# A change to a kernel

A Trainium2 kernel in raw Bass. Each change is traced through the code before it is run; then its result is given, and at the end why.

## The inputs

From the reference program:

~~~python
D_MODEL = 2048
BATCH = 1
SEQ = 256
DEPTH = 1
CHUNK = 64
Q_BLOCK = 128
MIX_WIDTH = D_MODEL
ATTN_WIDTH = MIX_WIDTH // 2
RET_WIDTH = MIX_WIDTH - ATTN_WIDTH
ATTN_HEADS = 8
HEAD_DIM = ATTN_WIDTH // ATTN_HEADS
KV_HEADS = 2
KV_WIDTH = KV_HEADS * HEAD_DIM
IDX_HEADS = 16
IDX_DIM = 64
TOPK_MAX = 256
RET_HEADS = 8
RET_DK = RET_WIDTH // RET_HEADS
RET_DV = RET_WIDTH // RET_HEADS
ROT_BASE = 10000.0
N_GROUPS = 4
EXPERTS_PER_GROUP = 8
N_EXPERTS = N_GROUPS * EXPERTS_PER_GROUP
TOP_EXPERTS = 2
EXPERT_FF = D_MODEL // 4
EPS = 1e-6
IN_SPLITS = (ATTN_WIDTH, KV_WIDTH, KV_WIDTH,
             IDX_HEADS * IDX_DIM, IDX_DIM, IDX_HEADS,
             RET_WIDTH, RET_WIDTH, RET_WIDTH, RET_WIDTH)
IN_WIDTH = sum(IN_SPLITS)
kernel_name = "hybrid_dsa_retention_hmoe"
_drawn_inputs = setup_inputs
def setup_inputs(seed: int = 0) -> dict:
    key = jax.random.key(seed)
    ks = jax.random.split(key, 16)
    f32 = jnp.float32
    def nrm(k, shape, fan_in):
        return jax.random.normal(k, shape, f32) * (fan_in ** -0.5)
    def gain(k, shape):
        return 1.0 + 0.01 * jax.random.normal(k, shape, f32)
    return {
        "x": jax.random.normal(ks[0], (BATCH, SEQ, D_MODEL), f32),
        "norm1_g": gain(ks[1], (DEPTH, D_MODEL)),
        "w_in": nrm(ks[2], (DEPTH, D_MODEL, IN_WIDTH), D_MODEL),
        "q_norm_g": gain(ks[3], (DEPTH, HEAD_DIM)),
        "k_norm_g": gain(ks[4], (DEPTH, HEAD_DIM)),
        "idx_k_ln_w": gain(ks[5], (DEPTH, IDX_DIM)),
        "idx_k_ln_b": 0.01 * jax.random.normal(ks[6], (DEPTH, IDX_DIM), f32),
        "ret_norm_g": gain(ks[7], (DEPTH, RET_WIDTH)),
        "w_out": nrm(ks[8], (DEPTH, MIX_WIDTH, D_MODEL), MIX_WIDTH),
        "norm2_g": gain(ks[9], (DEPTH, D_MODEL)),
        "w_group": nrm(ks[10], (DEPTH, D_MODEL, N_GROUPS), D_MODEL),
        "w_router": nrm(ks[11], (DEPTH, N_GROUPS, D_MODEL, EXPERTS_PER_GROUP), D_MODEL),
        "w1": nrm(ks[12], (DEPTH, N_EXPERTS, D_MODEL, EXPERT_FF), D_MODEL),
        "w3": nrm(ks[13], (DEPTH, N_EXPERTS, D_MODEL, EXPERT_FF), D_MODEL),
        "w2": nrm(ks[14], (DEPTH, N_EXPERTS, EXPERT_FF, D_MODEL), EXPERT_FF),
    }
def setup_inputs(seed=0):
    import zlib
    import numpy as np
    out = dict(_drawn_inputs(seed))
    spreads = {}
    factors = {'q_norm_g': 5.297,
     'k_norm_g': 6.074,
     'idx_k_ln_b': 4.309,
     'ret_norm_g': 4.447,
     'norm2_g': 3.047}
    for name, (base, spread) in spreads.items():
        noise = np.random.default_rng([zlib.crc32(name.encode()), seed]).standard_normal(out[name].shape)
        drawn = base * np.exp(spread * noise) if base else spread * noise
        out[name] = __import__('jax').numpy.asarray(drawn.astype(out[name].dtype))
    for name, factor in factors.items():
        out[name] = (out[name] * factor).astype(out[name].dtype)
    return out
~~~

## The kernel

This version passes the check below. Parts that the changes do not touch are left out, as marked.

~~~python
import math
from contextlib import ExitStack
import numpy as np
import concourse.bass as bass
from concourse import mybir
F32 = mybir.dt.float32
F32R = mybir.dt.float32r
I32 = mybir.dt.int32
U32 = mybir.dt.uint32
ALU = mybir.AluOpType
ACT = mybir.ActivationFunctionType
AX = mybir.AxisListType.X
P = 128
SEQ, D = 256, 2048
TH = SEQ // P
C = D // P
CHUNK = 64
HEADS, HD, KV = 8, 128, 2
# ... lines 19 to 21 left out
EXPERTS, FF = 32, 512
J = FF // P
EPS = 1e-6
IN_WIDTH = 1024 + 256 + 256 + 1024 + 64 + 16 + 4 * 1024
AQ, AK, AV, IQ, IK, IW, RQ, RK, RV, RG = 0, 1024, 1280, 1536, 2560, 2624, 2640, 3664, 4688, 5712
NB = 512
IN_BLOCKS = ([(IQ, NB), (IQ + NB, 304), (IQ + NB + 304, 288)] + [(AQ, NB), (AQ + NB, NB), (AK, NB)]
             + [(RQ + i * NB, NB) for i in range(8)])
BLOCKS = len(IN_BLOCKS)
SLOTS = 32
TEAM = P // SLOTS
PAIRS = TEAM // 2
WIDE = FF // 2
TEAMS = EXPERTS // TEAM
PASSES = SEQ // SLOTS
SENT, HIDDEN, OFF = -3.0e38, -1.0e38, -1.0e30
BLOCK_UNITS = 8
UNITS_IN = BLOCK_UNITS * BLOCKS
OUT_BLOCKS = D // NB
OUT_ORDER = ([(nb, e) for half in range(2) for nb in range(2) for e in range(4 * half, 4 * half + 4)]
             + [(nb, e) for nb in range(2, OUT_BLOCKS) for e in range(BLOCK_UNITS)])
UNITS = UNITS_IN + len(OUT_ORDER)
FLAT_FREE = 65
OUT_DONE = [UNITS_IN + OUT_ORDER.index((nb, BLOCK_UNITS - 1)) + 1 for nb in range(OUT_BLOCKS)]
RAW = 4
SPLIT = 4
NARROW = UNITS - 16
X_COLS = [(0, 512), (512, 1024), (1024, 2048)]
X_PARTS = len(X_COLS)
X_TURNS = {0: (2, 3), 2: (4, 5), 3: (6, 7)}
RING, EXTRA = 8, 4
UP_CHUNKS, DOWN_CHUNKS = 4 * TEAM, 2 * TEAM
TEAM_CHUNKS = UP_CHUNKS + DOWN_CHUNKS
LAST_GROUP = TEAM_CHUNKS - TEAM
LAST_COLS = [(0, NB), (NB, NB), (2 * NB, NB), (3 * NB, WIDE), (3 * NB + WIDE, WIDE)]
LAST_PIECES = [(0, 2, 0, NB), (0, 2, NB, NB), (0, 2, 2 * NB, NB), (0, 1, 3 * NB, NB),
               (1, 1, 3 * NB, WIDE), (1, 1, 3 * NB + WIDE, WIDE)]
LAST_BANKS = (4, 5, 6, 7, 0)
LAST_SCATTER = (3, 2, 1)
STORES = [(0, 2 * NB, 2), (2 * NB, NB, 3), (3 * NB, WIDE, 4), (3 * NB + WIDE, WIDE, 5)]
IDENT, BEFORE, ONES, COS, SIN, REL, IOTA = 0, 128, 256, 384, 512, 640, 896
GID = IOTA + SEQ + 8
CONSTS = GID + EXPERTS
SSQ, RSTD, QKS, QKR, MU, VAR, M8, NEG, SUM, RCP, RETS, RETR, EPS_AT, SSQ2, RSTD2, SLOT_RSTD = (
    0, 2, 4, 24, 44, 48, 52, 68, 84, 100, 116, 132, 148, 150, 158, 160)
LOG_GAMMA = [math.log1p(-2.0 ** (-5 - h)) for h in range(HEADS)]
def first_slot(k):
    return (4, 5, 0, 1, 6, 7, 2, 3)[k]
def chunk_slot(k):
    return k % RING
def first_parts(k):
    return {0: 2, 1: 2, 4: 2, 5: 2, **{RING + EXTRA + i: (4, 4, 2, 2)[i] for i in range(4)}}.get(k, 1)
FIRST_FILLS = [sum(first_parts(k) for k in (*range(RING), *range(RING + EXTRA, TEAM_CHUNKS))
                   if (first_slot(k) if k < RING else k % RING) == slot) for slot in range(RING)]
def fills(slot):
    return 3 if slot % 2 == 0 else 1
def first_landed(k):
    earlier = (*range(RING), *range(RING + EXTRA, k + 1))
    return 16 * sum(first_parts(i) for i in earlier if (first_slot(i) if i < RING else i % RING) == chunk_slot(k))
def chunk_landed(k):
    slot = chunk_slot(k)
    before = k // RING if slot % 2 == 0 else 0
    return 16 * (FIRST_FILLS[slot] - fills(slot) + before + 1)
def build(nc, x, norm1_g, w_in, q_norm_g, k_norm_g, idx_k_ln_w, idx_k_ln_b, ret_norm_g, w_out,
          norm2_g, w_group, w_router, w1, w3, w2, consts, out):
    ctx = ExitStack()
    with ctx:
        def sb(name, shape, dt=F32):
            return ctx.enter_context(nc.sbuf_tensor(name, shape, dt))
        def sem(name):
            return ctx.enter_context(nc.semaphore(name))
        base = (nc.sbuf_base + 31) // 32 * 32
        ring = sb("ring", [P, RING, 4096])
        def under_ring(name, at, n, dt=F32, parts=P):
            return nc.alloc_sbuf_tensor_at(name, [parts, n], dt, offset=base + 4 * at)
        FLAT = TH * IN_WIDTH
        flat = under_ring("flat", 0, FLAT)
# ... lines 99 to 113 left out
        xs = sb("xs", [P, TH, D])
# ... lines 115 to 124 left out
        ps = ctx.enter_context(nc.psum_tensor("ps", [P, 8, 512], F32))
        proj = flat[:, :].rearrange("p (t n) -> p t n", t=TH)
        ident = const[:, IDENT:IDENT + P]
        before = const[:, BEFORE:BEFORE + P]
# ... lines 129 to 133 left out
        xs_flat = xs[:, :, :].rearrange("p t n -> p (t n)")
# ... lines 135 to 156 left out
        def zhi(c, n=1):
            at = c % 8 // 2 * 1024 + c % 2 * SEQ
            return zT_half[c // 8][:, at:at + n * SEQ]
        def zlo(c, n=1):
            at = c % 8 // 2 * 1024 + 512 + c % 2 * SEQ
            return zT_half[c // 8][:, at:at + n * SEQ]
        def x2_block(th, nb):
            return xs[:, th, nb * NB:(nb + 1) * NB].rearrange("p (i c) -> p c i", c=C)
# ... lines 165 to 171 left out
        GATES = EXPERTS + GROUPS
# ... lines 173 to 186 left out
        y_sb = side_buf[:, 0:2048]
# ... lines 188 to 193 left out
        def hm_lhsT(m, j):
            at = SLOTS * (2 * (m % 2) + j // 2)
            return hm_T[:, 2 * (m // 2) + j % 2, at:at + SLOTS]
        out_t = out.rearrange("b (t p) d -> p (b t) d", p=P)
# ... lines 198 to 210 left out
        stored = sem("stored")
        ring_used, first_part_used = sem("ring_used"), sem("first_part_used")
        first_gathered, first_evacuated = sem("first_gathered"), sem("first_evacuated")
        raw_first, ones_set = sem("raw_first"), sem("ones_set")
        raw_landed = [sem(f"raw_landed{i}") for i in range(RAW)]
        hi_done, lo_done = sem("hi_done"), sem("lo_done")
        unit_used = sem("unit_used")
        z_turned = sem("z_turned")
        zT_hi_done, zT_lo_done = sem("zT_hi_done"), sem("zT_lo_done")
        zT_by_act, zT_by_dve = sem("zT_by_act"), sem("zT_by_dve")
        warmed, ssq_done, root_done, rstd_ready = sem("warmed"), sem("ssq_done"), sem("root_done"), sem("rstd_ready")
        evacuated = sem("evacuated")
        qk_ssq, qk_root, qk_done = sem("qk_ssq"), sem("qk_root"), sem("qk_done")
        qk_squared, qk_scaled = sem("qk_squared"), sem("qk_scaled")
        ik_var, ik_root = sem("ik_var"), sem("ik_root")
        eps_set = sem("eps_set")
        index_ready, rotated = sem("index_ready"), sem("rotated")
        bank_full, act_freed, dve_freed = sem("bank_full"), sem("act_freed"), sem("dve_freed")
        relu_read = sem("relu_read")
        scored, exp_done, prob_ready = sem("scored"), sem("exp_done"), sem("prob_ready")
        decay_ready, inner_ready = sem("decay_ready"), sem("inner_ready")
        ret_ssq, ret_root, ret_ready = sem("ret_ssq"), sem("ret_root"), sem("ret_ready")
        x2_done, first_half_done = sem("x2_done"), sem("first_half_done")
        ret_read, mix_hi, mix_lo, rt_hi = sem("ret_read"), sem("mix_hi"), sem("mix_lo"), sem("rt_hi")
        zT_copied, last_zT_copied, router_laid = sem("zT_copied"), sem("last_zT_copied"), sem("router_laid")
        logits_done, logits_turned, turned_read = sem("logits_done"), sem("logits_turned"), sem("turned_read")
        bias_ready, g_expd, e_expd = sem("bias_ready"), sem("g_expd"), sem("e_expd")
        slot_rstd_ready, acc_ready = sem("slot_rstd_ready"), sem("acc_ready")
        sel_ready, ranks_done, flag_ready = sem("sel_ready"), sem("ranks_done"), sem("flag_ready")
        totals_done = sem("totals_done")
        pick_ready, gather_done, h_e_ready = sem("pick_ready"), sem("gather_done"), sem("h_e_ready")
        gate_ready, gate_turned, gate_T_ready = sem("gate_ready"), sem("gate_turned"), sem("gate_T_ready")
        silu_done, hm_ready, hm_turned, hm_T_ready = (
            sem("silu_done"), sem("hm_ready"), sem("hm_turned"), sem("hm_T_ready"))
# ... lines 245 to 250 stand in the diff
        units = [(th, pair) for th in range(TH) for pair in range(HEADS // 2)]
        def s(*us):
            return [("s", u, "dve") for u in us]
        def a(kind, *what):
            return [(kind, w, "act") for w in what]
        uses = a("gr", 0) + a("ik", 0) + a("iq", 0, 1, 2, 3)
        uses += a("dots", *[(0, jj, par) for jj in range(2) for par in range(2)])
        uses += a("dots", *[(1, jj, par) for jj in range(4) for par in range(2)])
        uses += a("ak", 0) + a("aq", 0, 1, 2, 3) + s(0, 1) + a("pt", 0, 1) + s(2, 3)
        uses += a("o", 0, 1) + a("pt", 2, 3) + a("o", 2, 3) + s(4, 5) + a("pt", 4, 5) + s(6, 7)
        uses += a("o", 4, 5) + a("pt", 6, 7) + a("o", 6, 7)
        uses += a("rq", 0, 1, 2, 3) + a("rk", 0, 1, 2, 3)
        uses += [("rs", hh, "inner") for hh in range(HEADS)] + a("ro", 0, 1, 2, 3)
        uses += [("rt", k, "dve") for k in range(4)]
        number = {(kind, what): n for n, (kind, what, _) in enumerate(uses)}
        rt_turned = number[("rt", 3)] + 1
        def freed(n):
            who = uses[n][2]
            signal = {"act": act_freed, "dve": dve_freed, "inner": inner_ready}[who]
            return signal, sum(1 for w in uses[:n + 1] if w[2] == who)
        def bank(kind, what):
            return ps[:, 4 + number[(kind, what)] % 4, :]
        def first_bank(c):
            return (2, 3, 7)[c % 3]
        def zT_part(nb, th):
            return zT[:, nb % 2, :, th * P:(th + 1) * P]
        def block_cols(pos):
            return IN_BLOCKS[pos]
        def unit(u):
            if u >= UNITS_IN:
                nb, e = OUT_ORDER[u - UNITS_IN]
                return BLOCKS + nb, (2 * e, 2 * e + 1), NB
            pos, e = u // BLOCK_UNITS, u % BLOCK_UNITS
# ... lines 284 to 286 left out
        def split(part, u):
            at = part[split_slot(u) // 2] + split_slot(u) % 2 * 1024
            return w_split[:, at:at + 2 * unit(u)[2]]
        def raw(u):
            n = 2 * unit(u)[2]
            at = u // 2 % RAW * 2048 + u % 2 * n
            return raw_buf[:, at:at + n]
        def width(th):
# ... lines 295 to 297 left out
        def _(sp):
            def load_x(i):
                a, b = X_COLS[i]
                sp.dma_start(xs[:, :, a:b], x_t[:, :, a:b]).then_inc(x_in[i], 16)
# ... lines 302 to 329 left out
            def load_residual_place(cols):
                src = w1_v[2, :, 0:4096].rearrange("p (t n) -> p t n", t=TH)
                sp.dma_start(xs[:, :, cols], src[:, :, cols]).then_inc(extra_landed[0], 16)
# ... lines 333 to 337 left out
            for q in range(UNITS // 2):
# ... lines 339 to 358 left out
                if q == UNITS // 2 - 1:
# ... lines 360 to 362 left out
                    load_residual_place(slice(0, D // 2))
                if q >= RAW:
                    sp.wait_ge(lo_done, 2 * (q - RAW) + 2)
                at = raw_buf[:, q % RAW * 2048:(q % RAW + 1) * 2048]
                if 2 * q >= UNITS_IN:
                    nb, e = OUT_ORDER[2 * q - UNITS_IN]
                    src, c, col, n = w_out_v, 2 * e, nb * NB, NB
# ... lines 370 to 372 left out
                if q == 0:
                    sp.dma_start(at[:, 0:2 * n].rearrange("p (c n) -> p c n", c=2),
                                 src[:, c:c + 2, col:col + n]).then_inc(raw_first, 16)
                    sp.dma_start(at[:, 2 * n:4 * n].rearrange("p (c n) -> p c n", c=2),
                                 src[:, c + 2:c + 4, col:col + n]).then_inc(raw_landed[0], 16)
                else:
                    sp.dma_start(at[:, 0:4 * n].rearrange("p (c n) -> p c n", c=4),
                                 src[:, c:c + 4, col:col + n]).then_inc(raw_landed[q % RAW], 16)
                if q + 1 < X_PARTS:
                    load_x(q + 1)
                if q == FLAT_FREE:
                    sp.wait_ge(bank_full, rt_turned)
                if FLAT_FREE <= q < FLAT_FREE + 4:
                    load_first((2, 3, 6, 7)[q - FLAT_FREE])
            def matrices(it, number):
                for k in range(0, UP_CHUNKS, 2):
                    sp.wait_ge(ring_used, it * TEAM_CHUNKS + (k + 1 - RING + 1))
                    load_matrix(k, number)
            def team(it, number):
                matrices(it, number)
                for k in range(UP_CHUNKS, TEAM_CHUNKS):
                    sp.wait_ge(ring_used, it * TEAM_CHUNKS + (k - RING + 1))
                    load(k, number)
            def last_team(it):
                matrices(it, TEAMS - 1)
                for j in range(2):
                    for m in range(TEAM):
                        k = UP_CHUNKS + m
                        if j == 0:
                            sp.wait_ge(ring_used, it * TEAM_CHUNKS + (k - RING + 1))
                        row = slice(j * D, (j + 1) * D)
                        sp.dma_start(ring[:, chunk_slot(k), row],
                                     w2_v[(TEAMS - 1) * TEAM + m, 0, :, row]).then_inc(row_in[j], 16)
                for i, (j, rows, at, width) in enumerate(LAST_PIECES):
                    for m in range(TEAM):
                        k = LAST_GROUP + m
                        if i == 0:
                            sp.wait_ge(ring_used, it * TEAM_CHUNKS + (k - RING + 1))
                        src = w2_v[(TEAMS - 1) * TEAM + m, 1].rearrange("p (s n) -> p s n", s=2)
                        dst = ring[:, chunk_slot(k), :].rearrange("p (s n) -> p s n", s=2)
                        cols = slice(at, at + width)
                        sp.dma_start(dst[:, j:j + rows, cols], src[:, j:j + rows, cols]).then_inc(piece_in[i], 16)
                for at, width, parts in STORES:
                    sp.wait_ge(last_added, TH * parts)
                    cols = slice(at, at + width)
                    sp.dma_start(out_t[:, :, cols], xs[:, :, cols]).then_inc(stored, 16)
            sp.wait_ge(lo_done, UNITS - 6)
            load_first_half(0, 0)
            sp.wait_ge(unit_used, UNITS - 6)
            load_first_half(4, 0)
            sp.wait_ge(lo_done, UNITS - 4)
            load_first_half(0, 1)
            sp.wait_ge(unit_used, UNITS - 4)
            load_first_half(4, 1)
            sp.wait_ge(z_done, 2 * 3)
            sp.wait_ge(z_turned, 8 + 2 * 3)
            load_residual_place(slice(D // 2, 3 * NB))
            sp.wait_ge(lo_done, UNITS - 2)
            load_first_half(1, 0)
            sp.wait_ge(unit_used, UNITS - 2)
            load_first_half(5, 0)
            sp.wait_ge(lo_done, UNITS)
            load_first_half(1, 1)
            sp.wait_ge(unit_used, UNITS)
            load_first_half(5, 1)
            load_first_half(10, 0)
            sp.wait_ge(z_turned, 8 + 2 * OUT_BLOCKS)
            sp.wait_ge(z_done, 2 * OUT_BLOCKS)
            load_residual_place(slice(3 * NB, D))
            sp.wait_ge(logits_done, TH)
            load_first_half(10, 1)
            for first, a, b, parts, whole in ((0, 0, 1024, 1, 0), (0, 1024, 2048, 2, 0), (0, 2048, 3072, 3, 0),
                                              (0, 3072, 4096, 3, 2), (2, 0, 2048, 4, 2), (2, 2048, 4096, 4, 4)):
                sp.wait_ge(first_part_used, parts)
                if whole:
                    sp.wait_ge(ring_used, whole)
                for k in (RING + EXTRA + first, RING + EXTRA + first + 1):
                    load_part(k, a, b, ring[:, chunk_slot(k), :], landed[chunk_slot(k)])
            for k in range(RING + EXTRA + 4, TEAM_CHUNKS):
                sp.wait_ge(ring_used, k - RING + 1 if k >= 2 * RING + EXTRA else k - RING - EXTRA + 1)
                load(k, 0)
            with sp.Fori(1, TEAMS - 1) as it:
                team(it, it)
            sp.wait_ge(flag_ready, 1)
            over = sp.value_load(flag[0:1, 0:1], min_val=0, max_val=1)
            with sp.If(over > 0):
                team(TEAMS - 1, TEAMS - 1)
                with sp.Fori(1, PASSES - 1) as pass_:
                    with sp.Fori(0, TEAMS) as number:
                        team(pass_ * TEAMS + number, number)
                with sp.Fori(0, TEAMS - 1) as number:
                    team(number + (PASSES - 1) * TEAMS, number)
                last_team(PASSES * TEAMS - 1)
            with sp.Else():
                last_team(TEAMS - 1)
            sp.wait_ge(stored, 16 * len(STORES))
        @block.gpsimd
        def _(pool):
            pool.wait_ge(gains_in, 64)
            for th in range(TH):
                pool.wait_ge(qk_scaled, th + 1)
                a_q = proj[:, th, AQ:AK].rearrange("p (h d) -> p h d", d=HD)
                a_k = proj[:, th, AK:AV].rearrange("p (h d) -> p h d", d=HD)
                pool.tensor_tensor(a_q, a_q, gain_q.unsqueeze(1).broadcast_to([P, HEADS, HD]), ALU.mult)
                pool.tensor_tensor(a_k, a_k, gain_k.unsqueeze(1).broadcast_to([P, KV, HD]), ALU.mult).then_inc(qk_done, 1)
            n = 0
            pool.wait_ge(const_in, 16)
            for part, blocks in ((RQ, 8), (RK, 10)):
                pool.wait_ge(evacuated, 2 * blocks)
                for th in range(TH):
                    v = proj[:, th, part:part + 1024].rearrange("p (h a d) -> p h a d", h=HEADS, a=2)
                    cos = const[:, COS + th * 64:COS + th * 64 + 64].unsqueeze(1).broadcast_to([P, HEADS, 64])
                    sin = const[:, SIN + th * 64:SIN + th * 64 + 64].unsqueeze(1).broadcast_to([P, HEADS, 64])
                    pool.tensor_tensor(rot[:, 0], v[:, :, 0, :], cos, ALU.mult)
                    pool.tensor_tensor(rot[:, 1], v[:, :, 1, :], sin, ALU.mult)
                    pool.tensor_tensor(rot[:, 2], v[:, :, 0, :], sin, ALU.mult)
                    pool.tensor_tensor(rot[:, 3], v[:, :, 1, :], cos, ALU.mult).then_inc(pool_order, 1)
                    n += 1
                    pool.wait_ge(pool_order, n)
                    pool.tensor_tensor(v[:, :, 0, :], rot[:, 0], rot[:, 1], ALU.subtract)
                    pool.tensor_tensor(v[:, :, 1, :], rot[:, 2], rot[:, 3], ALU.add).then_inc(rotated, 1)
                    pool.wait_ge(rotated, n)
            for nb in range(OUT_BLOCKS):
                for th in range(TH):
                    pool.wait_ge(x2_done, 2 * nb + th + 1)
                    pool.tensor_copy(z_block(th, nb), x2_block(th, nb)).then_inc(z_done, 1)
            pool.wait_ge(z_done, 2 * OUT_BLOCKS)
            pool.wait_ge(ring_used, 3 * TEAM)
            for nb in range(OUT_BLOCKS):
                for th in range(TH):
                    pool.tensor_copy(x2_block(th, nb), z_block(th, nb)).then_inc(acc_ready, 1)
        @block.scalar
        def _(act):
# ... lines 506 to 511 left out
            nc.scalar.copy(g_col[:, :], ps[:, 2, 0:C]).then_inc(g_ready, 1)
# ... lines 513 to 518 left out
            def square_x(th):
                nc.scalar.activation((half_buf, idx_buf)[th][:, :], xs[:, th, :], ACT.Square,
                                     accum_out=st[:, SSQ + th:SSQ + th + 1]).then_inc(ssq_done, 1)
            def round_unit(u):
# ... lines 523 to 530 left out
                nc.scalar.copy(split(W_HI, u), raw(u)).then_inc(hi_done, 1)
# ... lines 532 to 538 left out
            def take(kind, what, dst, extra=None, func=None):
# ... lines 540 to 544 left out
                if func is None:
                    nc.scalar.copy(dst, src).then_inc(act_freed, 1)
# ... lines 547 to 554 left out
            def exps(*us):
                for u in us:
                    th = units[u][0]
                    act.wait_ge(scored, u + 1)
                    for b in range(2):
                        p_u = prob[:, u % 4, b, 0:width(th)]
# ... lines 561 to 563 left out
            def take_pt(*us):
                for u in us:
                    if u >= 2:
                        act.wait_ge(bank_full, number[("o", u - 2)] + 1)
                    take("pt", u, p_t[u % 2][:, 0:2 * width(units[u][0])])
            def take_o(*us):
                for u in us:
                    th, pr = units[u]
                    act.wait_ge(bank_full, number[("o", u)] + 1)
                    nc.scalar.copy(mixedT(2 * pr, 2).rearrange("p (h t) -> p h t", h=2)[:, :, th * P:(th + 1) * P],
# ... lines 574 to 580 left out
            def square_x2(nb):
                for th in range(TH):
                    act.wait_ge(x2_done, 2 * nb + th + 1)
                    i = 2 * nb + th
                    if nb < OUT_BLOCKS - 2:
                        src, dst = xs[:, th, nb * NB:(nb + 1) * NB], half_buf[:, nb * 1024:nb * 1024 + NB]
                    else:
                        act.wait_ge(z_done, 2 * nb + th + 1)
                        src = z_block(th, nb)
                        dst = side_buf[:, 4096:4096 + NB].rearrange("p (c i) -> p c i", c=C)
# ... lines 591 to 593 left out
            def copy_zT(nb):
                for th in range(TH):
                    act.wait_ge(z_turned, 8 + 2 * nb + th + 1)
                    turned = ps[:, 6 + th, :].rearrange("p (c t) -> p c t", c=4)
                    if nb < OUT_BLOCKS - 1:
                        nc.scalar.copy(zT_part(nb, th), turned).then_inc(zT_copied, 1)
                    else:
                        for i in range(2):
                            nc.scalar.copy(zT_part(nb, th)[:, 2 * i:2 * i + 2, :],
                                           turned[:, 2 * i:2 * i + 2, :]).then_inc(last_zT_copied, 1)
            for u in range(UNITS):
# ... lines 605 to 613 left out
                if u == 7:
                    act.wait_ge(ssq_done, TH)
                    act.wait_ge(warmed, 1)
                    norm_root(st[:, RSTD:RSTD + TH], st[:, SSQ:SSQ + TH], D, root_done)
# ... lines 618 to 683 left out
                if u in (107, 109):
                    for k in range(u - 107, u - 105):
# ... lines 686 to 690 left out
                        nc.scalar.copy(proj[:, :, RQ + col:RQ + col + 2 * HD].rearrange("p t (h d) -> p h t d", h=2),
                                       o).then_inc(act_freed, 1)
                if u == UNITS_IN - 1:
                    for i in range(4):
                        act.wait_ge(act_freed, freed(number[("o", 7)])[1])
                        act.wait_ge(unit_used, UNITS_IN - 4)
                        nc.scalar.copy(zhi(2 * i, 2), mixedT(2 * i, 2)).then_inc(mix_hi, 1)
# ... lines 698 to 713 left out
            nc.scalar.copy(turned_logits, ps[:, 5, 128:128 + SEQ]).then_inc(turned_read, 1)
# ... lines 715 to 720 left out
            norm_root(st[:, RSTD2:RSTD2 + TH], st[:, RSTD2:RSTD2 + TH], D, root_done)
# ... lines 722 to 738 left out
            for th in range(TH):
                nc.scalar.activation(g_exp[:, th, :], g_in[:, th, :], ACT.Exp, bias=small[:, th, 0:1],
                                     accum_out=small[:, th, 1:2]).then_inc(g_expd, 1)
            for th in range(TH):
                nc.scalar.activation(small[:, th, 3:4], top8[:, th, 1, 1:2], ACT.Exp, bias=small[:, th, 2:3],
                                     scale=st[:, RSTD2 + th:RSTD2 + th + 1]).then_inc(e_expd, 1)
            gathered(0, (2, 3))
            def slot_rstd(it):
                act.wait_ge(gather_done, it * 4 + 4)
                nc.scalar.copy(st[:, SLOT_RSTD:SLOT_RSTD + PAIRS], ps[:, 7, 0:PAIRS]).then_inc(slot_rstd_ready, 1)
            slot_rstd(0)
            def activate(it):
                act.wait_ge(slot_rstd_ready, it + 1)
                act.wait_ge(ring_used, it * TEAM_CHUNKS + UP_CHUNKS)
                for a in range(PAIRS):
                    cols = slice(a * WIDE, (a + 1) * WIDE)
                    nc.scalar.activation(e_sb[:, cols], ps[:, 0, cols], ACT.Silu,
                                         scale=st[:, SLOT_RSTD + a:SLOT_RSTD + a + 1]).then_inc(silu_done, 1)
            def turned(it, more=True):
                act.wait_ge(hm_turned, it + 1)
                if more:
                    slot_rstd(it + 1)
                nc.scalar.copy(hm_T.rearrange("p j s -> p (j s)"), ps[:, 2, :]).then_inc(hm_T_ready, 1)
                act.wait_ge(gate_turned, it + 2)
                nc.scalar.copy(gate_T, ps[:, 3, 0:2 * P]).then_inc(gate_T_ready, 1)
            def team(it):
                activate(it)
                gathered(it + 1)
                turned(it)
                act.wait_ge(ring_used, it * TEAM_CHUNKS + TEAM_CHUNKS)
                for n in range(4):
                    nc.scalar.copy(y_sb[:, n * NB:(n + 1) * NB], ps[:, 4 + n, :]).then_inc(y_ready, 1)
            def last_team(it):
                activate(it)
# ... lines 773 to 780 stand in the diff
            over = act.value_load(flag[0:1, 0:1], min_val=0, max_val=1)
            with act.If(over > 0):
                with act.Fori(TEAMS - 1, PASSES * TEAMS - 1) as it:
                    team(it)
                last_team(PASSES * TEAMS - 1)
            with act.Else():
                last_team(TEAMS - 1)
        @block.vector
        def _(v):
            order = [0]
            def ordered(ins):
                order[0] += 1
                ins.then_inc(dve_order, 1)
                v.wait_ge(dve_order, order[0])
            V = nc.vector
            V.memset(half_buf[:, 0:NB], 1.0).then_inc(ones_set, 1)
            V.memset(st[:, EPS_AT:EPS_AT + 1], EPS).then_inc(eps_set, 1)
            v.wait_ge(g_ready, 1)
            def rest_z(k):
                v.wait_ge(zT_hi_done, 2 * k + 2)
                for c in (2 * k, 2 * k + 1):
                    V.scalar_tensor_tensor(zlo(c), ps[:, 4 + k % 4, c % 2 * 256:(c % 2 + 1) * 256],
                                           g_col[:, c:c + 1], zhi(c).bitcast(F32), ALU.mult, ALU.subtract).then_inc(zT_lo_done, 1)
            def rest_unit(u):
                v.wait_ge(hi_done, u + 1)
                V.tensor_tensor(split(W_LO, u), raw(u), split(W_HI, u).bitcast(F32), ALU.subtract).then_inc(lo_done, 1)
            ik = proj[:, :, IK:IK + ID]
            iw = proj[:, :, IW:IW + IH]
            heads = HEADS + KV
            def centre_ik():
                v.wait_ge(evacuated, 6)
                ordered(V.tensor_reduce(st[:, MU:MU + 2], ik, AX, ALU.add))
                ordered(V.tensor_scalar(st[:, MU:MU + 2], st[:, MU:MU + 2], 1.0 / ID, None, ALU.mult))
                ordered(V.tensor_tensor(ik, ik, st[:, MU:MU + 2].unsqueeze(2).broadcast_to([P, TH, ID]), ALU.subtract))
# ... lines 815 to 833 left out
            def qk_scale(th):
# ... lines 835 to 837 left out
                part = proj[:, th, AQ:AV].rearrange("p (h d) -> p h d", d=HD)
                r = st[:, QKR + heads * th:QKR + heads * (th + 1)]
                V.tensor_tensor(part, part, r.unsqueeze(2).broadcast_to([P, heads, HD]), ALU.mult).then_inc(qk_scaled, 1)
            dots = [(th, jj, par) for th, jn in ((0, 2), (1, 4)) for jj in range(jn) for par in range(2)]
            def index_scores(*ns):
                for n in ns:
                    th, jj, par = dots[n]
                    w, per = width(th), NB // width(th)
# ... lines 846 to 855 left out
            def hide():
                for th in range(TH):
                    w = width(th)
                    last = V.memset(score[0:CHUNK, th, w - CHUNK:w], HIDDEN)
                ordered(last)
            def choose(rounds):
                for _ in range(rounds):
                    for th in range(TH):
                        last = V.max(st[:, M8 + 8 * th:M8 + 8 * th + 8], score[:, th, 0:width(th)])
                    ordered(last)
                    for th in range(TH):
                        sc = score[:, th, 0:width(th)]
                        last = V.match_replace(sc, st[:, M8 + 8 * th:M8 + 8 * th + 8], sc, SENT)
                    ordered(last)
            def mask():
                for th in range(TH):
                    w = width(th)
                    last = V.tensor_scalar(bias[:, th, 0:w], score[:, th, 0:w], SENT, OFF, ALU.is_gt, ALU.mult)
                ordered(last)
            def scores(*us):
                for u in us:
                    th = units[u][0]
                    w = width(th)
# ... lines 879 to 889 left out
            def probs(*us):
                for u in us:
                    w = width(units[u][0])
# ... lines 893 to 934 left out
            def add_mixed(nb, th):
                xo = xs[:, th, nb * NB:(nb + 1) * NB]
                V.tensor_tensor(xo, xo, ps[:, 2 * (nb % 2) + th, :], ALU.add).then_inc(x2_done, 1)
            def router_weights():
                v.wait_ge(router_in, 80)
                v.wait_ge(g2_in, 32)
                for c0, part in gates_parts:
                    n = part.shape[1]
                    g2 = g2_gate[:, c0:c0 + n].unsqueeze(2)
                    for g in range(GROUPS):
                        V.tensor_tensor(part[:, :, g * 8:g * 8 + 8],
                                        stage_r[:, g].rearrange("p (c n) -> p c n", c=C)[:, c0:c0 + n],
                                        g2.broadcast_to([P, n, PER_GROUP]), ALU.mult)
                    V.tensor_tensor(part[:, :, EXPERTS:GATES], stage_g.rearrange("p (c n) -> p c n", c=C)[:, c0:c0 + n],
# ... lines 949 to 1085 left out
            for th in range(TH):
                n = mark(V.scalar_tensor_tensor(comb[:, th, :], oh[:, th, 1, :], small[:, th, 6:7], comb[:, th, :],
                                                ALU.mult, ALU.add))
            v.wait_ge(dve_order, n)
            v.sem_inc(added, 16)
            v.sem_inc(scattered, 8)
            v.sem_inc(y_ready, 4)
            v.sem_inc(gate_turned, 1)
            v.sem_inc(gate_T_ready, 1)
            def team(it, more=True, scattering=True):
                v.wait_ge(gate_turned, it + 1)
                i, col = slots(posm, it)
                V.tensor_tensor(gate_p, col, i, ALU.is_equal).then_inc(pick_step, 1)
                v.wait_ge(pick_step, it + 1)
                V.tensor_tensor(gate_p, gate_p, slots(comb, it)[1], ALU.mult).then_inc(gate_ready, 1)
                v.wait_ge(gather_done, it * 4 + 4)
                if more:
                    pick_tokens(it + 1)
                if scattering:
                    add_scattered(it)
                for a in range(PAIRS):
                    cols = slice(a * WIDE, (a + 1) * WIDE)
                    v.wait_ge(silu_done, it * PAIRS + (a + 1))
                    last = V.scalar_tensor_tensor(hm[:, cols].rearrange("p (s q) -> p s q", s=2),
                                                  ps[:, 1, cols].rearrange("p (q s) -> p s q", s=2),
                                                  st[:, SLOT_RSTD + a:SLOT_RSTD + a + 1],
                                                  e_sb[:, cols].rearrange("p (q s) -> p s q", s=2), ALU.mult, ALU.mult)
                last.then_inc(hm_ready, 1)
            def add_scattered(it):
                for s in range(8):
                    v.wait_ge(scattered, it * 8 + (s + 1))
                    th, n = s // 4, s % 4
                    xo = xs[:, th, n * NB:(n + 1) * NB]
# ... lines 1119 to 1127 stand in the diff
            v.wait_ge(acc_ready, 2 * OUT_BLOCKS)
            with v.Fori(1, TEAMS - 1) as it:
                team(it)
            v.wait_ge(flag_ready, 1)
            over = v.value_load(flag[0:1, 0:1], min_val=0, max_val=1)
            with v.If(over > 0):
                with v.Fori(TEAMS - 1, PASSES * TEAMS - 1) as it:
                    team(it)
                last_team(PASSES * TEAMS - 1)
            with v.Else():
                last_team(TEAMS - 1)
        @block.tensor
        def _(pe):
            mm = nc.tensor.matmul
            def turn_x(k):
                part = next(i for i, (a, b) in enumerate(X_COLS) if 2 * k * P < b)
                pe.wait_ge(x_in[part], 16)
                if k >= 4:
                    pe.wait_ge(zT_lo_done, 2 * (k - 4) + 2)
                for c in (2 * k, 2 * k + 1):
                    for th in range(TH):
                        at = (2 * (c % 2) + th) * P
                        last = nc.tensor.transpose(ps[:, 4 + k % 4, at:at + P], xs[:, th, c * P:(c + 1) * P], ident)
                last.then_inc(z_turned, 1)
            pe.wait_ge(ones_set, 1)
            for n in (NB, NB, NB // 2):
                mm(ps[:, 6, 0:n], half_buf[:, 0:P], half_buf[:, 0:n], start=True, stop=True)
            pe.wait_ge(ident_in, 16)
            pe.wait_ge(g1_in, 16)
            nc.tensor.transpose(ps[:, 2, 0:C], g_rows[:, :], const[0:C, IDENT:IDENT + C]).then_inc(g_turned, 1)
            turn_x(0)
            turn_x(1)
            for n in (NB, NB // 2):
                mm(ps[:, 3, 0:n], half_buf[:, 0:P], half_buf[:, 0:n], start=True, stop=True)
            def project_first():
                n = unit(0)[2]
                wh, wl = ([split(w, 0)[:, c * n:(c + 1) * n] for c in range(2)] for w in (W_HI, W_LO))
                part = [(c, th, slice(th * P, (th + 1) * P)) for c in range(2) for th in range(TH)]
                pe.wait_ge(zT_hi_done, 2)
                pe.wait_ge(hi_done, 1)
                for c, th, t in part:
                    mm(ps[:, th, 0:n], zhi(c)[:, t], wh[c], start=(c == 0), stop=False)
                pe.wait_ge(zT_lo_done, 2)
                for c, th, t in part:
                    mm(ps[:, th, 0:n], zlo(c)[:, t], wh[c], start=False, stop=False)
                pe.wait_ge(lo_done, 1)
                for c, th, t in part:
                    last = mm(ps[:, th, 0:n], zhi(c)[:, t], wl[c], start=False, stop=False)
                last.then_inc(unit_used, 1)
            def project(u):
# ... lines 1178 to 1199 left out
                for c, th in order:
# ... lines 1201 to 1204 left out
                    t = slice(th * P, (th + 1) * P)
# ... lines 1206 to 1222 left out
            def head_pair(part, k):
                return [proj[:, th, part + hh * HD:part + (hh + 1) * HD] for hh in (2 * k, 2 * k + 1) for th in range(TH)]
            def dots(th, *jjs):
                w = width(th)
                per = NB // w
                for jj in jjs:
                    pe.wait_ge(*freed(number[("iq", (per * jj + per - 1) // 2)]))
                    banks = [fill("dots", (th, jj, par)) for par in range(2)]
                    for i in range(per):
                        for par in range(2):
                            rows = slice(ID * par, ID * par + ID)
# ... lines 1234 to 1236 left out
            def scores(*us):
                for u in us:
# ... lines 1239 to 1241 left out
                    for k in range(2):
                        last = mm(b[:, k * 256:k * 256 + width(th)], aqT[:, 2 * pr + k, th * P:(th + 1) * P],
                                  akT[:, pr // 2, 0:width(th)], start=True, stop=True)
# ... lines 1245 to 1282 left out
            def turn_z2(nb):
                for th in range(TH):
# ... lines 1285 to 1287 left out
                    for cc in range(4):
                        rows = xs[:, th, nb * NB:(nb + 1) * NB].rearrange("p (q c) -> p c q", c=4)[:, cc, :]
                        last = nc.tensor.transpose(ps[:, 6 + th, cc * P:(cc + 1) * P], rows, ident)
                    last.then_inc(z_turned, 1)
            def gates(c):
                c0, part = gates_parts[c >= gates_parts[1][0]]
                return part[:, c - c0, :]
            def gates_wide(c):
                at = COS + c * GATES
                return const[:, at:at + 64]
# ... lines 1298 to 1398 left out
            for _ in range(2):
                mm(ps[:, 0, :], ident, const[:, 0:NB], start=True, stop=True)
# ... lines 1401 to 1405 left out
            def gather(g, j):
                if j == 3:
                    pe.wait_ge(rstd_ready, 3)
                    for m in range(TEAM):
                        for h in range(2):
                            part = slice(SLOTS * (2 * (m % 2) + h), SLOTS * (2 * (m % 2) + h + 1))
                            for th in range(TH):
                                mm(ps[part, 7, m // 2:m // 2 + 1], pick_p[:, th, m, :], st[:, RSTD2 + th:RSTD2 + th + 1],
# ... lines 1414 to 1432 left out
            def scatter(it):
                pe.wait_ge(y_ready, it * 4 + 4)
                pe.wait_ge(gate_T_ready, it + 1)
                for s in range(8):
# ... lines 1437 to 1439 left out
                    mm(ps[:, 3 - s % 2, :], gate_T[:, th * P:(th + 1) * P], y_sb[:, n * NB:(n + 1) * NB],
# ... lines 1441 to 1453 left out
            def up(it, pair, up, half, here=None, chunks=range(8)):
# ... lines 1455 to 1460 left out
                for cc in chunks:
# ... lines 1462 to 1466 left out
                    for m in range(2):
                        slots = slice(SLOTS * (2 * pair + m), SLOTS * (2 * pair + m + 1))
                        for h in range(2):
                            part = slice(SLOTS * (2 * m + h), SLOTS * (2 * m + h + 1))
                            last = mm(ps[part, up, pair * WIDE:(pair + 1) * WIDE], h_e[:, c, slots],
                                      w[m][:, cc * NB + h * WIDE:cc * NB + (h + 1) * WIDE],
# ... lines 1473 to 1500 left out
            def down(it, halves):
                for half in halves:
                    ks = [UP_CHUNKS + TEAM * half + m for m in range(TEAM)]
                    w = [landed_now(it, k) for k in ks]
                    for j in (2 * half, 2 * half + 1):
                        for n in range(4):
                            for m in range(TEAM):
                                part = slice(SLOTS * m, SLOTS * (m + 1))
                                last = mm(ps[part, 4 + n, :], hm_lhsT(m, j),
                                          w[m][:, j % 2 * D + n * NB:j % 2 * D + (n + 1) * NB],
# ... lines 1511 to 1537 left out
                turn_hm(it)
                pe.wait_ge(h_e_ready, it * 4 + 8)
                turn_gate(it)
                pe.wait_ge(hm_T_ready, it + 1)
                down(it, range(2))
            def last_row(j):
                pe.wait_ge(row_in[j], 16 * TEAM)
                for (col, width), bank in zip(LAST_COLS, LAST_BANKS):
                    for m in range(TEAM):
                        at = j * D + col
                        mm(ps[SLOTS * m:SLOTS * (m + 1), bank, 0:width], hm_lhsT(m, j),
                           ring[:, chunk_slot(UP_CHUNKS + m), at:at + width], start=(j == 0), stop=False)
            def last_begin(it):
                turn_hm(it)
                turn_gate(it)
                pe.wait_ge(hm_T_ready, it + 1)
                last_row(0)
                pe.wait_ge(gate_T_ready, it + 2)
            def last_end():
                last_row(1)
                def piece(i):
                    j0, rows, first, whole = LAST_PIECES[i]
                    pe.wait_ge(piece_in[i], 16 * TEAM)
                    for (col, width), bank in zip(LAST_COLS, LAST_BANKS):
                        if not first <= col < first + whole:
                            continue
                        for j in range(j0, j0 + rows):
                            for m in range(TEAM):
                                at = j * D + col
                                last = mm(ps[SLOTS * m:SLOTS * (m + 1), bank, 0:width], hm_lhsT(m, 2 + j),
                                          ring[:, chunk_slot(LAST_GROUP + m), at:at + width],
                                          start=False, stop=(j == 1))
                        if j0 + rows == 2:
                            last.then_inc(y_whole, 1)
# ... lines 1572 to 1577 stand in the diff
                            pe.wait_ge(last_added, s - 2)
                        mm(ps[:, LAST_SCATTER[s % 3], 0:width], gate_T[:, th * P:(th + 1) * P], y_sb[:, at:at + width],
                           start=True, stop=True).then_inc(scattered, 1)
                piece(0)
                scatter_cols(0)
                piece(1)
                scatter_cols(1)
                piece(2)
                piece(3)
                scatter_cols(2)
                piece(4)
                piece(5)
                scatter_cols(3)
                scatter_cols(4)
            first_team()
            with pe.Fori(0, TEAMS - 1) as it:
                turn_over(it)
            pe.wait_ge(flag_ready, 1)
            over = pe.value_load(flag[0:1, 0:1], min_val=0, max_val=1)
            with pe.If(over < 1):
                last_begin(TEAMS - 1)
            with pe.Else():
                with pe.Fori(TEAMS - 1, PASSES * TEAMS - 1) as it:
                    turn_over(it)
                last_begin(PASSES * TEAMS - 1)
            last_end()
def constants():
    t = np.zeros((P, CONSTS), np.float32)
    p = np.arange(P)
    t[:, IDENT:IDENT + P] = np.eye(P)
    t[:, BEFORE:BEFORE + P] = p[:, None] < p[None, :]
    t[:, ONES:ONES + P] = 1.0
    inv = np.float32(1.0) / (np.float32(10000.0) ** np.linspace(0.0, 1.0, HD // 2, dtype=np.float32))
    ang = (np.arange(SEQ, dtype=np.float32)[:, None] * inv[None, :]).astype(np.float32)
    for th in range(TH):
# ... lines 1613 to 1622 left out
def kernel(**inputs):
# ... lines 1624 to 1629 left out
    out = nc.dram_tensor("out_dram", [1, SEQ, D], F32, kind="ExternalOutput").ap()
# ... lines 1631 to 1633 left out
~~~

## The check

Each version is built for the chip and then run in the instruction-level simulator with its race detector on. The run must end, and the outputs must be finite and agree with the reference within bounds. A version can fail by a data race, a semaphore race, a deadlock, NaN or inf, wrong values, a read of memory that it has not written, or a refusal by the build. The simulator fills memory that was never written with NaN and refuses most reads of bytes that still belong to an earlier tile.

## Change 1, to the kernel above

~~~diff
--- before.py
+++ after.py
@@ -245,6 +245,7 @@
         y_ready, scattered, added = sem("y_ready"), sem("scattered"), sem("added")
         row_in = [sem(f"row_in{j}") for j in range(2)]
         last_y_ready, last_added = sem("last_y_ready"), sem("last_added")
+        last_y_second = sem("last_y_second")
         y_whole, piece_in = sem("y_whole"), [sem(f"piece_in{i}") for i in range(len(LAST_PIECES))]
         pick_step = sem("pick_step")
         dve_order, act_order, pool_order = sem("dve_order"), sem("act_order"), sem("pool_order")
@@ -773,8 +774,9 @@
                 turned(it, more=False)
                 for i, (at, width) in enumerate(LAST_COLS):
                     act.wait_ge(y_whole, i + 1)
-                    nc.scalar.copy(y_sb[:, at:at + width],
-                                   ps[:, LAST_BANKS[i], 0:width]).then_inc(last_y_ready, 1)
+                    part = width // 2 if i < 3 else width
+                    nc.scalar.copy(y_sb[:, at:at + part],
+                                   ps[:, LAST_BANKS[i], 0:part]).then_inc(last_y_ready, 1)
             with act.Fori(0, TEAMS - 1) as it:
                 team(it)
             act.wait_ge(flag_ready, 1)
@@ -1119,9 +1121,16 @@
                     V.tensor_tensor(xo, xo, ps[:, 3 - s % 2, :], ALU.add).then_inc(added, 1)
             def last_team(it):
                 team(it, more=False)
+                def copy_second_part(i):
+                    v.wait_ge(y_whole, i + 1)
+                    (at, width), part = LAST_COLS[i], LAST_COLS[i][1] // 2
+                    V.tensor_copy(y_sb[:, at + part:at + width],
+                                  ps[:, LAST_BANKS[i], part:width]).then_inc(last_y_second, 1)
                 for s in range(TH * len(LAST_COLS)):
+                    (at, width), th = LAST_COLS[s // TH], s % TH
+                    if s // TH < 3 and th == 0:
+                        copy_second_part(s // TH)
                     v.wait_ge(scattered, it * 8 + (8 + s + 1))
-                    (at, width), th = LAST_COLS[s // TH], s % TH
                     xo = xs[:, th, at:at + width]
                     V.tensor_tensor(xo, xo, ps[:, LAST_SCATTER[s % 3], 0:width], ALU.add).then_inc(last_added, 1)
             team(0, scattering=False)
@@ -1572,6 +1581,8 @@
                 def scatter_cols(i):
                     at, width = LAST_COLS[i]
                     pe.wait_ge(last_y_ready, i + 1)
+                    if i < 3:
+                        pe.wait_ge(last_y_second, i + 1)
                     for th in range(TH):
                         s = TH * i + th
                         if s >= 3:
~~~

### Trace

1. The hunks in order.
 - Names: adds the semaphore `last_y_second`.
 - Scalar `last_team`: for i < 3 the copy from `ps[:, LAST_BANKS[i], ...]` into `y_sb` shrinks to `part = width // 2` columns. For i = 3, 4 it keeps the whole width.
 - Vector `last_team`: `copy_second_part(i)` waits `y_whole` ≥ i + 1, reads `ps[:, LAST_BANKS[i], part:width]`, writes `y_sb[:, at + part:at + width]` and increments `last_y_second`. It is called before the add of s = 0, 2, 4. The unpacking of `(at, width), th` moves above the wait.
 - Tensor `scatter_cols(i)`: for i < 3 an extra wait `last_y_second` ≥ i + 1.

2. Shapes and coverage. `LAST_COLS` is (0, 512), (512, 512), (1024, 512), (1536, 256), (1792, 256).
 - For i = 0 ScalarE writes y_sb 0:256 from bank 4 columns 0:256, and VectorE writes y_sb 256:512 from bank 4 columns 256:512.
 - For i = 1 the two write 512:768 and 768:1024 from bank 5. For i = 2 they write 1024:1280 and 1280:1536 from bank 6.
 - For i = 3, 4 ScalarE alone writes 1536:1792 from bank 7 and 1792:2048 from bank 0.
 All 2048 columns have one writer, and source and destination columns match. A VectorE copy from PSUM into SBUF with one PSUM input is legal.

3. Is each `y_sb` column written before the scatter reads it? `scatter_cols(0)` waits `last_y_ready` ≥ 1 and `last_y_second` ≥ 1. Each name has one increment per i and one incrementing engine, and both increments ride on the copies themselves. The third trip needs 3 and 3. The last trips, i = 3 and 4, need only `last_y_ready` 4 and 5, where no second part exists. The added `pe.wait_ge(last_y_second, i + 1)` covers the halves that ScalarE no longer writes.

4. Can the new VectorE waits close a cycle?
 - TensorE `piece(0)` covers columns 0:512 with j0 + rows = 2, so `y_whole` becomes 1. VectorE copies, `last_y_second` becomes 1, and the scatters s = 0, 1 run with no `last_added` wait.
 - VectorE adds s = 0, 1. TensorE meanwhile runs `piece(1)`, and `y_whole` reaches 2 without needing VectorE. VectorE then copies part 1, and s = 2, 3 follow; s = 3 needs `last_added` ≥ 1, which s = 0 has given.
 - `piece(2)` gives `y_whole` 3. `piece(3)` has j0 + rows = 1 and gives none. VectorE adds s = 2, 3 and copies part 2. The scatter s = 4 needs `last_added` 2 and s = 5 needs 3, both from earlier adds.
 - `piece(4)` and `piece(5)` give 4 and 5. The scatters s = 6 to 9 need `last_added` 4 to 7, and VectorE makes no more copies.
 Every wait is met by something issued earlier, so no cycle arises.

5. Does the VectorE write to `y_sb` overtake an older reader? The previous `scatter(it)` reads `y_sb` on TensorE. `last_team` on VectorE first runs `team(it, more=False)`, whose `add_scattered(it)` waits for all eight `scattered` increments of that round, and those ride on matmuls that read `y_sb`. The lines that place `scatter` in the round are left out, but those counted waits precede the copy on the VectorE queue.

6. Is the bank complete when VectorE reads it? `last.then_inc(y_whole, 1)` sits on the last matmul of the column, which covers j = 1 and m = 3. Matmuls complete in program order, so all four quadrants of bank 4 hold the full sum at `y_whole` = 1. No later printed matmul in this tail targets banks 4, 5 or 6, since the scatters use banks 3, 2 and 1. No write hits a bank while it is being read.

7. Do the two readers of one bank meet? ScalarE runs `act.wait_ge(y_whole, i + 1)` and then reads `ps[:, LAST_BANKS[i], 0:part]`. VectorE runs `v.wait_ge(y_whole, i + 1)` and then reads `ps[:, LAST_BANKS[i], part:width]`.
 - At i = 0 both address bank 4 on all 128 partitions, columns 0:256 against 256:512. One 2 KiB bank holds 512 fp32 columns, so this is one bank in all four quadrants.
 - `last_y_ready` is waited on only by TensorE, and so is `last_y_second`. Neither reader waits for the other, and the same increment releases both.
 - The Trainium skill's page on PSUM says that two engines in one bank and quadrant at once collide, a ScalarE read with a VectorE read included, and disjoint columns of the bank do not help. The hardware does not arbitrate; it raises an error, and colliding reads mostly return wrong data.
 No line closes this suspicion.

8. Is the overlap real in time? For i = 0 VectorE has finished `add_scattered` and the `hm` products long before, because `hm_ready` leads to `hm_turned`, then `hm_T_ready`, then the last rows. Its next instruction is the new copy. ScalarE has finished `turned(it, more=False)` and sits at the same wait. Both are idle when `y_whole` reaches 1, and each reads 256 columns. For i = 1, 2 VectorE may arrive later, after its adds, but nothing orders it there either.

9. How does the rest of the kernel treat a shared bank? `rest_z(k)` waits `zT_hi_done` ≥ 2k + 2 before VectorE reads either half of bank 4 + k % 4, although its first half needs only the first of the two. In `activate`, ScalarE reads bank 0 while the VectorE product reads bank 1. The first pair is kept apart by a wait for the whole bank and the second by using different banks, and the new pair has neither.

10. Do both branches matter? `last_team` is built in the If and in the Else, and exactly one runs. The pair of unordered reads therefore occurs on every run, whatever the flag.

11. Weighing. Coverage, readiness of `y_sb`, the matmul order and the absence of a cycle all hold. The fault left is ScalarE and VectorE reading bank 4 with no order between them, both released by the first `y_whole` increment, and again in banks 5 and 6. The forecast is a PSUM bank conflict reported as a race, first at i = 0. The doubt is whether the check counts two reads of disjoint columns as a conflict; if it does not, the values would agree.

Verdict before the run: it fails with a data race (chance of passing: 20 in 100).

### Result

The version failed with a data race.

~~~text
PsumBankConflict: PSUM bank conflict (core 0): Activation READ(ps) and the earlier DVE READ(ps) both use PSUM bank 4, partitions 0-31, and nothing orders them: the earlier instruction is DVE instruction #473 and engine Activation is only synchronized with DVE instructions through #472.
Prior Instruction I-2913 : DVE TensorCopy wait:S[y_whole]>=1 out=[dt.float32@side_buf_set+256:[[8192, 128], [1, 256]]] in=[dt.float32@ps_set+2304:[[4096, 128], [1, 256]]]  update:S[last_y_second]++1
Current Instruction I-1847 : ACT TensorCopy wait:S[y_whole]>=1 out=[dt.float32@side_buf_set:[[8192, 128], [1, 256]]] in=[dt.float32@ps_set+2048:[[4096, 128], [1, 256]]]  update:S[last_y_ready]++1
~~~

## Trying a fix

Step 7 found it: I-2913 (DVE #473) is the i = 0 `V.tensor_copy`, I-1847 the ScalarE copy; Activation is synchronized only through DVE #472. Waiting on `last_y_ready` orders the VectorE copies after ScalarE's in banks 4, 5 and 6, keeping both halves.

~~~diff
--- before.py
+++ after.py
@@ -1123,5 +1123,5 @@
                 team(it, more=False)
                 def copy_second_part(i):
-                    v.wait_ge(y_whole, i + 1)
+                    v.wait_ge(last_y_ready, i + 1)
                     (at, width), part = LAST_COLS[i], LAST_COLS[i][1] // 2
                     V.tensor_copy(y_sb[:, at + part:at + width],
~~~

ScalarE increments `last_y_ready` once per copy, after its own wait on `y_whole`, so count i + 1 orders VectorE after both the matmuls and the ScalarE read. The existing `silu_done` wait carries matmul order through ScalarE likewise. ScalarE's tail copies wait only on `y_whole`, and `piece(i)` precedes `scatter_cols(i)`, so no cycle arises. A second fault hidden behind the first remains a small risk, chiefly in the left-out lines. Chance of passing: 93 in 100.

The patched version passed the check.

The pass confirms that waiting on `last_y_ready` orders the two readers of banks 4, 5 and 6; the patched version was not run on a chip. The patch cures the fault. It gives up the overlap of the two halves of one bank, but VectorE still copies the second halves. The try's `silu_done` comparison rests on left-out `ring_used` increments; the patch does not rest on it.

## Why change 1 failed

The deciding rule comes from both the message and the PSUM page of the Trainium skill: two engines in one bank and quadrant must be ordered, reads included, whatever the columns. Before the change ScalarE alone evacuated these banks after `y_whole`, so there was no second reader.

On a chip the fault would matter if the reads overlapped: that page reports `PSUM_COLLISION` and mostly wrong data for a ScalarE read against a VectorE read. This kernel on a chip: not run.

The trace in hindsight. The trace's forecast was right, and step 7 decided it.

Step 6 has one false sentence: "No later printed matmul in this tail targets banks 4, 5 or 6". After `y_whole` reaches 1, `piece(1)` writes bank 5 and `piece(2)` writes bank 6. What holds is that no later printed matmul writes a bank after that bank's own `y_whole` increment, so the step's conclusion stands.

Step 5 rests partly on the left-out lines of `scatter`, and step 9 on the left-out writers of `zT_hi_done`. Step 8's timing is likely but was not needed, since the checker asks for order.

The doubt in step 11, whether two reads of disjoint columns count as a conflict, is settled for the checker. The patched version passed with both column halves kept and only the order added, so the split itself was not the fault.

To carry over. When a change lets two of TensorE, ScalarE and VectorE access one PSUM bank in the same 32-partition quadrant, check that waits, directly or through another engine, order the two accesses. Disjoint columns, and the fact that both only read, do not replace that wait.
